# A change to a kernel

A Trainium2 kernel in Tile for eight cores. Each change is traced through the code before it is run; then its result is given, and at the end why.

## The inputs

From the reference program:

~~~python
D_MODEL = 2048
BATCH = 1
SEQ = 512
DEPTH = 1
CHUNK = 64
Q_BLOCK = 128
HEAD_DIM = 128
D_MIX = D_MODEL
D_SB = D_MIX // 2
D_CH = D_MIX - D_SB
N_HEADS_SB = D_SB // HEAD_DIM
N_HEADS_CH = D_CH // HEAD_DIM
LEFT_CHUNKS = 8
BAND = LEFT_CHUNKS + 1
REL_CLIP = 256
N_REL = REL_CLIP + CHUNK
D_IN = 4 * D_SB + 4 * D_CH
NORM_EPS = 1e-6
NEG_BIG = -1e30
kernel_name = "hybrid_stickbreak_chunkband_trunk"
_drawn_inputs = setup_float32
def setup_float32(seed: int = 0) -> dict:
    key = jax.random.key(0)
    ks = jax.random.split(key, 8)
    x = jax.random.normal(ks[0], (BATCH, SEQ, D_MODEL), jnp.float32)
    norm_g = 1.0 + 0.02 * jax.random.normal(ks[1], (DEPTH, D_MODEL), jnp.float32)
    w_in = jax.random.normal(ks[2], (DEPTH, D_MODEL, D_IN), jnp.float32) * D_MODEL ** -0.5
    q_norm_g = 1.0 + 0.02 * jax.random.normal(ks[3], (DEPTH, HEAD_DIM), jnp.float32)
    k_norm_g = 1.0 + 0.02 * jax.random.normal(ks[4], (DEPTH, HEAD_DIM), jnp.float32)
    rel_bias = 0.1 * jax.random.normal(ks[5], (DEPTH, N_HEADS_CH, N_REL), jnp.float32)
    w_out = jax.random.normal(ks[6], (DEPTH, D_MIX, D_MODEL), jnp.float32) * D_MIX ** -0.5
    return {"x": x, "norm_g": norm_g, "w_in": w_in, "q_norm_g": q_norm_g,
            "k_norm_g": k_norm_g, "rel_bias": rel_bias, "w_out": w_out}
def setup_float32(seed=0):
    import zlib
    import numpy as np
    out = dict(_drawn_inputs(seed))
    spreads = {}
    factors = {'norm_g': 6.422, 'q_norm_g': 8.0, 'k_norm_g': 8.0, 'rel_bias': 8.0}
    for name, (base, spread) in spreads.items():
        noise = np.random.default_rng([zlib.crc32(name.encode()), seed]).standard_normal(out[name].shape)
        drawn = base * np.exp(spread * noise) if base else spread * noise
        out[name] = __import__('jax').numpy.asarray(drawn.astype(out[name].dtype))
    for name, factor in factors.items():
        out[name] = (out[name] * factor).astype(out[name].dtype)
    return out
def setup_inputs():
    return {k: jnp.asarray(v).astype(jnp.bfloat16) for k, v in setup_float32(0).items()}
~~~

## The kernel

This version passes the check below.

~~~python
import math
import concourse.bass as bass
from concourse import mybir
from concourse.libnrt import (
    PhysicalAddress,
    get_dma_mask_from_physical,
    logical_to_physical_core_id,
)
BF = mybir.dt.bfloat16
F32 = mybir.dt.float32
F32R = mybir.dt.float32r
ALU = mybir.AluOpType
ACT = mybir.ActivationFunctionType
AX = mybir.AxisListType
ENG = mybir.EngineType
ALL = [list(range(8))]
EPS = 1e-6
SCALE = 128 ** -0.5
NEG = -1e30
QA, KA, VA, GA, QB, KB, VB, GB = range(8)
LOCAL = 6
XCH = [(256 * c, 256) for c in range(3)]
ZOFF = {0: 0, 1: 512, 3: 896, 2: 1024}
def input_shard_spec():
    mesh = ("core_a", "core_b", "hbm")
    return {"rel_bias": (None, mesh, None)}
def kernel(tc, ins, outs):
    nc = tc.nc
    x, w_in, w_out = ins["x"], ins["w_in"], ins["w_out"]
    out = outs[0]
    with (
        tc.sbuf_pool(name="c", bufs=1) as P,
        tc.sbuf_pool(name="rot", bufs=4) as R,
        tc.psum_pool(name="acc", bufs=3) as PA,
        tc.psum_pool(name="tr", bufs=2) as PT,
        tc.psum_pool(name="zz", bufs=1) as PZ,
        tc.tile_pool(name="dram", bufs=1, space=bass.MemoryType.DRAM) as PD,
        tc.manual_schedule(engines={ENG.PE, ENG.Activation, ENG.DVE, ENG.Pool, ENG.SP}),
    ):
        def bank(name):
            return PA.tile([128, 512], F32, name=name, tag="bank")
        def small(name, dt=F32):
            return PT.tile([128, 512], dt, name=name, tag="tr")
        recv_sb = [P.tile([128, 8, 256], BF, name=f"recv_sb{h}") for h in range(2)]
        recv_x = [P.tile([128, 8, n], F32, name=f"recv_x{n}") for n in (193, 129)]
        recv_ch = [P.tile([128, 8, 256], BF, name=f"recv_ch{h}") for h in range(2)]
        fin = [[P.tile([128, 8, 128], BF, name=f"fin{t}{c}") for c in range(2)] for t in range(4)]
        with tc.collective(replica_groups=ALL, shared_outs=[*(r[:] for r in recv_x + recv_sb + recv_ch), *(f[:] for t in fin for f in t)], sems=14) as cc:
            ones_b = P.tile([128, 512], BF, name="ones_b")
            nc.vector.memset(ones_b[:], 1.0)
            ident = P.tile([128, 128], BF, name="ident")
            nc.gpsimd.affine_select(out=ident[:], in_=ones_b[:, :128], pattern=[[1, 128]], compare_op=ALU.is_equal, fill=0.0, base=0, channel_multiplier=-1)
            vecs = P.tile([16, 128], BF, name="vecs")
            xs = P.tile([128, 4, 2048], BF, name="xs")
            xv = x[0].rearrange("(tb p) d -> p tb d", p=128)
            def load_x(eng, c, t0=0, t1=4):
                o, n = XCH[c]
                eng.dma_start(out=xs[:, t0:t1, o:o + n], in_=xv[:, t0:t1, o:o + n])
            load_x(nc.scalar, 0, 0, 2)
            load_x(nc.scalar, 0, 2, 4)
            pid = nc.sync.partition_id()
            nc.scalar.dma_start(out=vecs[0:16, :], in_=ins["norm_g"][0].rearrange("(k p) -> k p", p=128))
            load_x(nc.scalar, 1)
            nc.scalar.preload_act_table_set("natural_log_exp_and_others")
            row = P.tile([1, 768], BF, name="row")
            nc.gpsimd.dma_start(out=row[:, 64:384], in_=ins["rel_bias"][0])
            gqk = P.tile([128, 2], BF, name="gqk")
            for i, g in enumerate(("q_norm_g", "k_norm_g")):
                nc.gpsimd.dma_start(out=gqk[:, i:i + 1], in_=ins[g][0].rearrange("(p o) -> p o", o=1))
            neg_b = P.tile([128, 128], BF, name="neg_b")
            nc.vector.memset(neg_b[:], -1.0)
            cst = P.tile([128, 2], F32, name="cst")
            nc.vector.memset(cst[:, 0:1], EPS)
            nc.vector.memset(cst[:, 1:2], math.log(EPS))
            anti = P.tile([128, 128], BF, name="anti")
            nc.gpsimd.affine_select(out=anti[:], in_=ones_b[:, :128], pattern=[[1, 128]], compare_op=ALU.is_equal, fill=0.0, base=-127, channel_multiplier=1)
            tri = P.tile([128, 128], BF, name="tri")
            nc.gpsimd.affine_select(out=tri[:], in_=neg_b[:], pattern=[[-1, 128]], compare_op=ALU.is_gt, fill=0.0, base=0, channel_multiplier=1)
            ident_r = P.tile([128, 128], F32R, name="ident_r")
            nc.vector.tensor_copy(ident_r[:], ident[:])
            ones_r = P.tile([128, 128], F32R, name="ones_r")
            nc.vector.tensor_copy(ones_r[:], ones_b[:, :128])
            nc.gpsimd.tensor_copy(row[:, 0:64], row[:, 64:128])
            nc.gpsimd.tensor_copy(row[:, 384:768], row[:, 383:384].to_broadcast([1, 384]))
            ext = PD.tile([1, 768], BF, name="ext")
            flip = P.tile([1, 768], BF, name="flip")
            nc.gpsimd.tensor_copy(flip[:], row[:, ::-1])
            nc.gpsimd.dma_start(out=ext[:], in_=flip[:])
            wv = w_in[0].rearrange("(k p) (s h c) -> p k s h c", p=128, s=8, h=8)
            wa = [P.tile([128, 4, 128], BF, name=f"wa{k}") for k in range(LOCAL)]
            wb = {s: P.tile([128, 16, 128], BF, name=f"wb{s}") for s in range(8)}
            xo = [P.tile([128, n], BF, name=f"xo{n}") for n in (384, 256)]
            def load_wa(k, s0=0, s1=4):
                nc.sync.dma_start(out=wa[k][:, s0:s1, :], in_=wv[:, k, s0:s1, bass.ds(pid, 1), :].rearrange("p s o c -> p s (o c)"))
            def load_wb(seg, k0, k1):
                return nc.sync.dma_start(out=wb[seg][:, k0:k1, :], in_=wv[:, k0:k1, seg, bass.ds(pid, 1), :].rearrange("p k o c -> p k (o c)"))
            load_wa(0, 0, 2)
            load_wa(0, 2, 4)
            load_wa(1)
            load_wa(2)
            def load_xo(b):
                o, n = ((768, 384), (1536, 256))[b]
                nc.sync.dma_start(
                    out=xo[b][:],
                    in_=x[0][:, o:o + 2 * n].rearrange("(q p) (g n) -> p q g n", p=128, g=2)[:, bass.ds(pid % 4, 1), bass.ds(pid // 4, 1), :].rearrange("p a b n -> p (a b n)"),
                )
            load_wa(3)
            load_x(nc.sync, 2)
            load_xo(0)
            load_xo(1)
            load_wa(4)
            load_wa(5)
            load_wb(KB, 0, LOCAL)
            load_wb(QB, 0, LOCAL)
            held = [load_wb(KA, 6, 8)]
            load_wb(QA, 6, 9)
            load_wb(KA, 8, 12)
            load_wb(QA, 9, 12)
            load_wb(GA, 6, 12)
            load_wb(VA, 6, 8)
            held.append(load_wb(KA, 12, 14))
            load_wb(KA, 14, 16)
            load_wb(QA, 12, 16)
            load_wb(GA, 12, 16)
            load_wb(VA, 8, 16)
            load_wb(KB, 6, 8)
            load_wb(KB, 8, 16)
            load_wb(QB, LOCAL, 16)
            bias = P.tile([128, 512], BF, name="bias")
            e = ext[:]
            nc.sync.dma_start(out=bias[:], in_=bass.AP(e.tensor, e.offset + 129, [[1, 128], [1, 512]]))
            load_wb(GB, 0, 4)
            load_wb(GB, 4, 16)
            load_wb(VB, 0, 16)
            wo = P.tile([128, 16, 256], BF, name="wo")
            xres = P.tile([128, 4, 256], BF, name="xres")
            wov = w_out[0].rearrange("(k p) (c r n) -> p k c r n", p=128, c=2, r=8)
            xrv = x[0].rearrange("(t p) (c r n) -> p t c r n", p=128, c=2, r=8)
            for dst, src in ((wo, wov), (xres, xrv)):
                for half in range(2):
                    nc.sync.dma_start(
                        out=dst[:, :, half * 128:(half + 1) * 128],
                        in_=src[:, :, half, bass.ds(pid, 1), :].rearrange("p k r n -> p k (r n)"),
                    )
            mm = nc.tensor.matmul
            warm = bank("warm")
            def warm_up(*ns):
                for n in ns:
                    mm(warm[:, :n], lhsT=ones_b[:, :128], rhs=ones_b[:, :n], start=True, stop=True)
            warm_up(512, 512, 512, 512, 192)
            gcol = P.tile([128, 18], F32, name="gcol")
            xg = [P.tile([128, 512], BF, name=f"xg{k}") for k in range(16)]
            pa_ps = PZ.tile([128, 1536], F32, name="pa_ps", tag="z")
            ka_ps, qa_ps, ga_ps = (pa_ps[:, i * 512:(i + 1) * 512] for i in range(3))
            tps = {}
            def x_turn(k, tbs):
                if k not in tps:
                    tps[k] = small(f"tp{k}", BF)
                for tb in tbs:
                    nc.tensor.transpose(tps[k][:, tb * 128:(tb + 1) * 128], xs[:, tb, k * 128:(k + 1) * 128], ident[:])
            def x_scale(k):
                tp = tps[k]
                nc.vector.tensor_scalar(out=xg[k][:], in0=tp[:], scalar1=gcol[:, k:k + 1], scalar2=None, op0=ALU.mult)
            def xpose(k):
                x_turn(k, range(4))
                x_scale(k)
            acc = {KA: ka_ps, QA: qa_ps, GA: ga_ps}
            va_ps = bank("va_ps")
            def v_a(k, tb, w):
                sl = slice(tb * 128, (tb + 1) * 128)
                mm(va_ps[:, sl], lhsT=xg[k][:, sl], rhs=w, start=k == 0 and tb == 0, stop=k == 15, skip_group_check=True)
            def proj_a(k, between=()):
                for seg in (KA, QA, GA):
                    if seg == GA:
                        for b in between:
                            xpose(b)
                    mm(acc[seg], lhsT=wa[k][:, seg, :], rhs=xg[k][:], start=k == 0, stop=False)
                for tb in range(4):
                    v_a(k, tb, wa[k][:, VA, :])
            def proj_b(seg, ks):
                if seg not in acc:
                    acc[seg] = bank(f"acc{seg}")[:]
                for k in ks:
                    mm(acc[seg], lhsT=wb[seg][:, k, :], rhs=xg[k][:], start=k == 0, stop=k == 15)
            x_turn(0, (0, 1))
            gps = warm[:, 0:8].bitcast(BF)
            nc.tensor.transpose(gps, vecs[0:16, :], ident[0:16, 0:16])
            nc.vector.tensor_copy(gcol[:, 0:16], gps)
            x_turn(0, (2, 3))
            x_scale(0)
            xpose(1)
            ssq = P.tile([128, 4, 3], F32, name="ssq")
            xm = [P.tile([128, n], F32, name=f"xm{n}") for n in (193, 129)]
            def square(src, n, dst, name):
                junk = R.tile([128, 640], BF, name=f"junk{name}", tag="junk")
                nc.scalar.activation(out=junk[:, :n], in_=src, func=ACT.Square, accum_out=dst)
            for c in (0, 1, "a", 2, "b"):
                if c in ("a", "b"):
                    i, n = (0, 384) if c == "a" else (1, 256)
                    square(xo[i][:], n, xm[i][:, n // 2:n // 2 + 1], c)
                else:
                    o, n = XCH[c]
                    for tb in range(4):
                        square(xs[:, tb, o:o + n], n, ssq[:, tb, c:c + 1], f"{c}_{tb}")
            rstd = P.tile([128, 4], F32, name="rstd")
            def row_rstd():
                ms = P.tile([128, 2, 4], F32, name="ms")
                nc.vector.tensor_reduce(out=ms[:, 0, :], in_=ssq[:], axis=AX.X, op=ALU.add)
                for r, o in zip(recv_x, (192, 128)):
                    nc.vector.tensor_tensor(out=ms[:, 1, :], in0=r[:, 0:4, o], in1=r[:, 4:8, o], op=ALU.add)
                    nc.vector.tensor_tensor(out=ms[:, 0, :], in0=ms[:, 0, :], in1=ms[:, 1, :], op=ALU.add)
                nc.scalar.activation(out=rstd[:], in_=ms[:, 0, :], func=ACT.Ln, scale=1.0 / 2048, bias=cst[:, 0:1])
                nc.scalar.activation(out=rstd[:], in_=rstd[:], func=ACT.Exp, scale=-0.5)
            proj_a(0)
            xpose(2)
            proj_a(1)
            xpose(3)
            proj_a(2)
            def send_x(b):
                n = (384, 256)[b]
                tpo = small(f"tpo{b}", BF)
                for i in range(n // 128):
                    nc.tensor.transpose(tpo[:, i * 128:(i + 1) * 128], xo[b][:, i * 128:(i + 1) * 128], ident[:])
                own = nc.vector.tensor_copy(xm[b][:, :n // 2].bitcast(BF), tpo[:, :n])
                tc.add_manual_dep(
                    held[b].ins, own.ins.name, mybir.DependencyInfo(mybir.DependencyClass.Sync, mybir.DependencyReason.SCHED_ONLY), reason="the broadcast's turn on the queues"
                )
                cc.remote_dma_broadcast_einops(recv_x[b][:], xm[b][:], remote_sem=cc.sems[12 + b], repeat="R p f -> S p R f")
                cc.wait_inc(cc.sems[12 + b], 16, acquire=[recv_x[b][:]])
            proj_a(3, (4, 5))
            send_x(0)
            proj_a(4)
            proj_a(5)
            nc.vector.tensor_scalar(out=gcol[:, 16:17], in0=gqk[:, 0:1], scalar1=SCALE, scalar2=None, op0=ALU.mult)
            nc.vector.tensor_copy(gcol[:, 17:18], gqk[:, 1:2])
            proj_b(KB, range(2))
            send_x(1)
            proj_b(KB, range(2, LOCAL))
            proj_b(QB, range(LOCAL))
            recv_b = [r[:].rearrange("p r f -> p (r f)").bitcast(BF).rearrange("p (g q f) -> p g q f", g=2, q=4) for r in recv_x]
            for k in range(LOCAL, 16):
                b, g, i = (0, (k - 6) // 3, (k - 6) % 3) if k < 12 else (1, (k - 12) // 2, k % 2)
                nc.vector.tensor_scalar(
                    out=xg[k][:].rearrange("p (q t) -> p q t", q=4), in0=recv_b[b][:, g, :, i * 128:(i + 1) * 128], scalar1=gcol[:, k:k + 1], scalar2=None, op0=ALU.mult
                )
                if k == 12:
                    row_rstd()
            proj_b(KA, range(6, 8))
            proj_b(QA, range(6, 9))
            proj_b(KA, range(8, 12))
            proj_b(QA, range(9, 12))
            proj_b(GA, range(6, 12))
            for k in (6, 7):
                for tb in range(4):
                    v_a(k, tb, wb[VA][:, k, :])
            proj_b(KA, range(12, 16))
            proj_b(QA, range(12, 16))
            diag = P.tile([128, 4, 128], F32R, name="diag")
            for tb in range(4):
                nc.vector.tensor_scalar(out=diag[:, tb, :], in0=ident_r[:], scalar1=rstd[:, tb:tb + 1], scalar2=None, op0=ALU.mult)
            rb_ps = small("rb_ps")
            mm(rb_ps[:], lhsT=ones_r[:], rhs=diag[:].rearrange("p t c -> p (t c)"), start=True, stop=True)
            rstd_b = P.tile([128, 512], F32, name="rstd_b")
            nc.scalar.copy(rstd_b[:], rb_ps[:])
            proj_b(GA, range(12, 16))
            ka = P.tile([128, 512], F32R, name="ka")
            nc.vector.tensor_tensor(out=ka[:], in0=ka_ps, in1=rstd_b[:], op=ALU.mult)
            qa = P.tile([128, 512], F32R, name="qa")
            nc.vector.scalar_tensor_tensor(out=qa[:], in0=qa_ps, scalar=SCALE, in1=rstd_b[:], op0=ALU.mult, op1=ALU.mult)
            va = P.tile([128, 4, 128], BF, name="va")
            def v_a_rest(tb):
                for k in range(8, 16):
                    v_a(k, tb, wb[VA][:, k, :])
            sq, ss, rr, nrm = {}, {}, {}, {}
            def hn_square(seg):
                sq[seg] = P.tile([128, 512], BF, name=f"sq{seg}")
                nc.scalar.activation(out=sq[seg][:], in_=acc[seg][:], func=ACT.Square)
            def hn_sum(seg):
                ss[seg] = small(f"ss{seg}")
                mm(ss[seg][:], lhsT=ones_b[:, :128], rhs=sq[seg][:], start=True, stop=True)
            def hn_mean(seg):
                rr[seg] = P.tile([128, 512], F32, name=f"rr{seg}")
                nc.vector.scalar_tensor_tensor(out=rr[seg][:], in0=ss[seg][:], scalar=1.0 / 128, in1=eps_b[:], op0=ALU.mult, op1=ALU.add)
            def hn_rsqrt(seg):
                nc.scalar.activation(out=rr[seg][:], in_=rr[seg][:], func=ACT.Ln)
                nc.scalar.activation(out=rr[seg][:], in_=rr[seg][:], func=ACT.Exp, scale=-0.5)
            def hn_scale(seg, col):
                nrm[seg] = P.tile([128, 512], F32R, name=f"n{seg}")
                dst = nrm[seg][:]
                if seg == QB:
                    dst = dst.rearrange("p (t c) -> p t c", c=128)[:, :, ::-1]
                nc.vector.scalar_tensor_tensor(
                    out=dst, in0=acc[seg][:].rearrange("p (t c) -> p t c", c=128), scalar=gcol[:, col:col + 1], in1=rr[seg][:].rearrange("p (t c) -> p t c", c=128), op0=ALU.mult, op1=ALU.mult
                ) if seg == QB else nc.vector.scalar_tensor_tensor(
                    out=dst, in0=acc[seg][:], scalar=gcol[:, col:col + 1], in1=rr[seg][:], op0=ALU.mult, op1=ALU.mult
                )
            gl, th, sg = {}, {}, {}
            def gate_scale(seg):
                gl[seg] = P.tile([128, 512], F32, name=f"gl{seg}")
                nc.vector.tensor_tensor(out=gl[seg][:], in0=acc[seg][:], in1=rstd_b[:], op=ALU.mult)
            def gate_tanh(seg):
                th[seg] = P.tile([128, 512], F32, name=f"th{seg}")
                nc.scalar.activation(out=th[seg][:], in_=gl[seg][:], func=ACT.Tanh, scale=0.5)
            def gate_mul(seg):
                sg[seg] = P.tile([128, 512], F32, name=f"sg{seg}")
                nc.vector.scalar_tensor_tensor(out=sg[seg][:], in0=th[seg][:], scalar=1.0, in1=gl[seg][:], op0=ALU.add, op1=ALU.mult)
            X, Y = slice(512, 1280), slice(0, 512)
            az = P.tile([128, 1280], F32, name="az")
            spt = P.tile([128, 1280], BF, name="spt")
            lst = P.tile([128, 1280], F32, name="lst")
            wt = P.tile([128, 1280], BF, name="wt")
            def causal(t, i):
                block = t[:, ZOFF[i]:ZOFF[i] + 128]
                nc.gpsimd.affine_select(out=block, in_=block, pattern=[[1, 128]], compare_op=ALU.is_gt, fill=0.0, base=0, channel_multiplier=-1)
            eps_b = P.tile([128, 512], F32, name="eps_b")
            nc.scalar.activation(out=eps_b[:], in_=rstd_b[:], func=ACT.Ln)
            nc.scalar.activation(out=eps_b[:], in_=eps_b[:], func=ACT.Exp, scale=-2.0, bias=cst[:, 1:2])
            gate_scale(GA)
            for tb in range(4):
                v_a_rest(tb)
            for tb in range(4):
                nc.scalar.activation(out=va[:, tb, :], in_=va_ps[:, tb * 128:(tb + 1) * 128], func=ACT.Copy, scale=rstd[:, tb:tb + 1])
            proj_b(KB, range(6, 8))
            zt = PZ.tile([128, 1536], F32, name="zt", tag="z")
            for i in (3, 1, 2, 0):
                o, n = ZOFF[i], 512 - 128 * i
                mm(zt[:, o:o + n], lhsT=ka[:, i * 128:(i + 1) * 128], rhs=qa[:, i * 128:], start=True, stop=True, skip_group_check=True)
            for sl in (X, Y):
                nc.scalar.activation(out=az[:, sl], in_=zt[:, sl], func=ACT.Abs)
            for sl in (X, Y):
                nc.scalar.activation(out=az[:, sl], in_=az[:, sl], func=ACT.Exp, scale=-1.0)
            for sl in (X, Y):
                nc.scalar.activation(out=az[:, sl], in_=az[:, sl], func=ACT.Ln, bias=1.0)
            proj_b(KB, range(8, 16))
            hn_square(KB)
            for sl in (X, Y):
                nc.vector.scalar_tensor_tensor(out=spt[:, sl], in0=zt[:, sl], scalar=0.0, in1=az[:, sl], op0=ALU.max, op1=ALU.add)
            for i in (3, 1, 2, 0):
                causal(spt, i)
            for sl in (X, Y):
                nc.vector.scalar_tensor_tensor(out=lst[:, sl], in0=zt[:, sl], scalar=0.0, in1=az[:, sl], op0=ALU.min, op1=ALU.subtract)
            proj_b(QB, range(LOCAL, 16))
            hn_sum(KB)
            hn_mean(KB)
            hn_square(QB)
            hn_rsqrt(KB)
            proj_b(GB, range(5))
            hn_sum(QB)
            hn_mean(QB)
            hn_rsqrt(QB)
            for i in (3, 1, 2, 0):
                o, n = ZOFF[i], 512 - 128 * i
                for j in range(i, 4):
                    oj = ZOFF[j]
                    mm(zt[:, o + (j - i) * 128:o + n], lhsT=(tri if j == i else neg_b)[:, :128], rhs=spt[:, oj:oj + 512 - 128 * j], start=j == i, stop=j == 3, skip_group_check=True)
            hn_scale(KB, 17)
            nc.vector.memset(bias[64:128, 448:512], NEG)
            nc.vector.tensor_tensor(out=lst[:, Y], in0=zt[:, Y], in1=lst[:, Y], op=ALU.add)
            hn_scale(QB, 16)
            nc.vector.tensor_tensor(out=lst[:, X], in0=zt[:, X], in1=lst[:, X], op=ALU.add)
            nc.scalar.preload_act_table_set("exp_and_others")
            for sl in (Y, X):
                nc.scalar.activation(out=wt[:, sl], in_=lst[:, sl], func=ACT.Exp)
            for i in (0, 3, 1, 2):
                causal(wt, i)
            gate_tanh(GA)
            proj_b(GB, range(5, 16))
            kn, qn = nrm[KB], nrm[QB]
            s01, s2, s3 = small("s01"), small("s2"), bank("s3")
            sct = {0: s01[:, 0:128], 1: s01[:, 128:384], 2: s2[:, 0:384], 3: s3[:]}
            def scores(tb):
                mm(sct[tb], lhsT=qn[:, tb * 128:(tb + 1) * 128], rhs=kn[:, :(tb + 1) * 128], start=True, stop=True, skip_group_check=True)
            ps, neg, nmax, den = {}, {}, {}, {}
            def row_max(tb):
                neg[tb] = P.tile([128, 128 * (tb + 1)], F32, name=f"neg{tb}")
                nmax[tb] = P.tile([128, 1], F32, name=f"nmax{tb}")
                nc.vector.tensor_tensor_reduce(
                    out=neg[tb][:], in0=sct[tb], in1=bias[:, (3 - tb) * 128:], scale=-1.0, scalar=3e38, op0=ALU.add, op1=ALU.min, accum_out=nmax[tb][:]
                )
            def row_exp(tb):
                ps[tb] = P.tile([128, 128 * (tb + 1)], BF, name=f"p{tb}")
                den[tb] = P.tile([128, 1], F32, name=f"den{tb}")
                nc.scalar.activation(out=ps[tb][:], in_=neg[tb][:], func=ACT.Exp, scale=-1.0, bias=nmax[tb][:], accum_out=den[tb][:])
            def row_div(*tbs):
                for tb in tbs:
                    nc.vector.reciprocal(den[tb][:], den[tb][:])
                for tb in tbs:
                    nc.vector.tensor_scalar(out=ps[tb][:], in0=ps[tb][:], scalar1=den[tb][:], scalar2=None, op0=ALU.mult)
            scores(0)
            scores(1)
            scores(2)
            scores(3)
            vb = [P.tile([128, 128], BF, name=f"vb{tb}") for tb in range(4)]
            vps = {}
            def v_mm(tb, k0=0, k1=16):
                if k0 == 0:
                    vps[tb] = bank(f"vb_ps{tb}")
                for k in range(k0, k1):
                    mm(vps[tb][:, :128], lhsT=xg[k][:, tb * 128:(tb + 1) * 128], rhs=wb[VB][:, k, :], start=k == 0, stop=k == 15)
            def v_evac(tb):
                nc.scalar.activation(out=vb[tb][:], in_=vps[tb][:, :128], func=ACT.Copy, scale=rstd[:, tb:tb + 1])
            def v_proj(tb):
                v_mm(tb)
                v_evac(tb)
            for tb in (1, 0, 3):
                row_max(tb)
            gate_scale(GB)
            gate_mul(GA)
            v_mm(0)
            ya = PZ.tile([128, 1536], F32, name="ya", tag="z")
            for i in range(4):
                mm(ya[:, i * 128:512], lhsT=va[:, i, :], rhs=wt[:, ZOFF[i]:ZOFF[i] + 512 - 128 * i], start=i == 0, stop=i == 3, skip_group_check=True)
            row_exp(1)
            row_exp(0)
            v_evac(0)
            gate_tanh(GB)
            def mix_a(h):
                sl = slice(h * 256, (h + 1) * 256)
                mixa = P.tile([128, 256], BF, name=f"mixa{h}")
                nc.vector.scalar_tensor_tensor(out=mixa[:], in0=ya[:, sl], scalar=0.5, in1=sg[GA][:, sl], op0=ALU.mult, op1=ALU.mult)
                cc.remote_dma_broadcast_einops(recv_sb[h][:], mixa[:], remote_sem=cc.sems[h], repeat="R p f -> S p R f")
                cc.wait_inc(cc.sems[h], 16, acquire=[recv_sb[h][:]])
            mix_a(0)
            row_max(2)
            row_exp(3)
            row_exp(2)
            row_div(1, 0)
            pT = {}
            def p_xpose(tb):
                tp = small(f"ptp{tb}")
                n = 128 * (tb + 1)
                for sb in range(tb + 1):
                    mm(tp[:, sb * 128:(sb + 1) * 128], lhsT=ps[tb][:, sb * 128:(sb + 1) * 128], rhs=anti[:], start=sb == 0, stop=True, skip_group_check=True)
                q = P.tile([128, n], BF, name=f"pT{tb}")
                if tb == 2:
                    nc.vector.tensor_copy(q[:], tp[:, :n])
                else:
                    nc.scalar.copy(q[:], tp[:, :n])
                pT[tb] = q
            def mix_b(h):
                yps = yz[:, h * 512:h * 512 + 256]
                for tb in (2 * h, 2 * h + 1):
                    for sb in range(tb + 1):
                        o = tb % 2 * 128
                        mm(yps[:, o:o + 128], lhsT=vb[sb][:], rhs=pT[tb][:, sb * 128:(sb + 1) * 128], start=o == 0 and sb == 0, stop=sb == tb, skip_group_check=True)
                mb = P.tile([128, 256], BF, name=f"mb{h}")
                nc.vector.scalar_tensor_tensor(out=mb[:], in0=yps, scalar=0.5, in1=sg[GB][:, h * 256:(h + 1) * 256], op0=ALU.mult, op1=ALU.mult)
                cc.remote_dma_broadcast_einops(recv_ch[h][:], mb[:], remote_sem=cc.sems[2 + h], repeat="R p f -> S p R f")
                cc.wait_inc(cc.sems[2 + h], 16, acquire=[recv_ch[h][:]])
            ops = {}
            def out_a(tb, c, r0=0, r1=8):
                if r0 == 0:
                    ops[tb, c] = (small if c else bank)(f"o_ps{tb}{c}")
                o = tb % 2 * 128
                for r in range(r0, r1):
                    mm(ops[tb, c][:, :128], lhsT=recv_sb[tb // 2][:, r, o:o + 128], rhs=wo[:, r, c * 128:(c + 1) * 128], start=r == 0, stop=False)
            def out_b(tb, c):
                o = tb % 2 * 128
                for r in range(8):
                    mm(ops[tb, c][:, :128], lhsT=recv_ch[tb // 2][:, r, o:o + 128], rhs=wo[:, 8 + r, c * 128:(c + 1) * 128], start=False, stop=r == 7)
                nc.vector.tensor_tensor(out=fin[tb][c][:, 0, :], in0=ops[tb, c][:, :128], in1=xres[:, tb, c * 128:(c + 1) * 128], op=ALU.add)
            mix_a(1)
            yz = PZ.tile([128, 1536], F32, name="yz", tag="z")
            gate_mul(GB)
            row_div(2, 3)
            v_proj(1)
            v_mm(2)
            p_xpose(1)
            p_xpose(0)
            v_evac(2)
            v_mm(3, 0, 12)
            mix_b(0)
            v_mm(3, 12, 16)
            v_evac(3)
            p_xpose(2)
            p_xpose(3)
            out_a(0, 0)
            mix_b(1)
            out_a(0, 1)
            out_a(1, 0)
            out_a(1, 1)
            out_a(2, 0, 0, 4)
            for tb in range(4):
                for c in range(2):
                    if tb >= 2:
                        out_a(tb, c, 4 if (tb, c) == (2, 0) else 0)
                    out_b(tb, c)
            for arm in tc.SwitchCoreId([ENG.Pool], n=128):
                def phys(rank):
                    return logical_to_physical_core_id(arm.logical - arm.logical % 8 + rank, arm.node_id_4)
                me = arm.logical % 8
                dst = phys(0)
                if me:
                    pa = PhysicalAddress.from_phys(dst, node_id=arm.node_id_4)
                    for t in range(4):
                        for c in range(2):
                            cc.remote_dma(
                                fin[t][c][:, me, :], fin[t][c][:, 0, :], remote_sem=cc.sems[4 + 2 * t + c],
                                pid=pa.pnc, routing_id=pa.rid, dma_engine_mask=get_dma_mask_from_physical(phys(me), dst),
                            )
                else:
                    inc = sum(bin(get_dma_mask_from_physical(phys(r), dst)).count("1") for r in range(1, 8))
                    for t in range(4):
                        for c in range(2):
                            cc.wait_inc(cc.sems[4 + 2 * t + c], inc, acquire=[fin[t][c][:]])
            with tc.If(pid == 0):
                for t in range(4):
                    for c in range(2):
                        nc.sync.dma_start(out=out[0, t * 128:(t + 1) * 128, c * 1024:(c + 1) * 1024], in_=fin[t][c][:].rearrange("p r n -> p (r n)"))
~~~

## The check

Each version is built for the chip and then run in the instruction-level simulator with its race detector on. The run must end, and the outputs must be finite and agree with the reference within bounds. A version can fail by a data race, a semaphore race, a deadlock, NaN or inf, wrong values, a read of memory that it has not written, or a refusal by the build. The simulator fills memory that was never written with NaN and refuses most reads of bytes that still belong to an earlier tile. Tile gives a tile its slot at its first write; tiles of one tag take their slots in the order in which the code first writes them, while other ready work may be reordered; a deadlock over slots is found when the kernel is built.

## Change 1, to the kernel above

~~~diff
--- before.py
+++ after.py
@@ -44,8 +44,12 @@
         recv_sb = [P.tile([128, 8, 256], BF, name=f"recv_sb{h}") for h in range(2)]
         recv_x = [P.tile([128, 8, n], F32, name=f"recv_x{n}") for n in (193, 129)]
         recv_ch = [P.tile([128, 8, 256], BF, name=f"recv_ch{h}") for h in range(2)]
-        fin = [[P.tile([128, 8, 128], BF, name=f"fin{t}{c}") for c in range(2)] for t in range(4)]
-        with tc.collective(replica_groups=ALL, shared_outs=[*(r[:] for r in recv_x + recv_sb + recv_ch), *(f[:] for t in fin for f in t)], sems=14) as cc:
+        fin = {}
+        for t in range(4):
+            for c, h, n in ((0, 1, 128), (1, 2, 64)) if t < 3 else ((0, 1, 128), (1, 1, 64), (2, 1, 64)):
+                fin[t, c] = P.tile([128, h, 8, n], BF, name=f"fin{t}{c}")
+        pieces = sorted(fin)
+        with tc.collective(replica_groups=ALL, shared_outs=[*(r[:] for r in recv_x + recv_sb + recv_ch), *(f[:] for f in fin.values())], sems=6 + len(fin)) as cc:
             ones_b = P.tile([128, 512], BF, name="ones_b")
             nc.vector.memset(ones_b[:], 1.0)
             ident = P.tile([128, 128], BF, name="ident")
@@ -134,14 +138,12 @@
             load_wb(VB, 0, 16)
             wo = P.tile([128, 16, 256], BF, name="wo")
             xres = P.tile([128, 4, 256], BF, name="xres")
-            wov = w_out[0].rearrange("(k p) (c r n) -> p k c r n", p=128, c=2, r=8)
-            xrv = x[0].rearrange("(t p) (c r n) -> p t c r n", p=128, c=2, r=8)
+            wov = w_out[0].rearrange("(k p) m -> p k m", p=128)
+            xrv = x[0].rearrange("(t p) m -> p t m", p=128)
             for dst, src in ((wo, wov), (xres, xrv)):
-                for half in range(2):
-                    nc.sync.dma_start(
-                        out=dst[:, :, half * 128:(half + 1) * 128],
-                        in_=src[:, :, half, bass.ds(pid, 1), :].rearrange("p k r n -> p k (r n)"),
-                    )
+                for o, m0, n in ((0, 0, 128), (128, 1024, 64), (192, 1536, 64)):
+                    run = src[:, :, m0:m0 + 8 * n].rearrange("p k (r n) -> p k r n", r=8)
+                    nc.sync.dma_start(out=dst[:, :, o:o + n], in_=run[:, :, bass.ds(pid, 1), :].rearrange("p k r n -> p k (r n)"))
             mm = nc.tensor.matmul
             warm = bank("warm")
             def warm_up(*ns):
@@ -225,8 +227,8 @@
                 tc.add_manual_dep(
                     held[b].ins, own.ins.name, mybir.DependencyInfo(mybir.DependencyClass.Sync, mybir.DependencyReason.SCHED_ONLY), reason="the broadcast's turn on the queues"
                 )
-                cc.remote_dma_broadcast_einops(recv_x[b][:], xm[b][:], remote_sem=cc.sems[12 + b], repeat="R p f -> S p R f")
-                cc.wait_inc(cc.sems[12 + b], 16, acquire=[recv_x[b][:]])
+                cc.remote_dma_broadcast_einops(recv_x[b][:], xm[b][:], remote_sem=cc.sems[4 + b], repeat="R p f -> S p R f")
+                cc.wait_inc(cc.sems[4 + b], 16, acquire=[recv_x[b][:]])
             proj_a(3, (4, 5))
             send_x(0)
             proj_a(4)
@@ -448,17 +450,21 @@
                 cc.remote_dma_broadcast_einops(recv_ch[h][:], mb[:], remote_sem=cc.sems[2 + h], repeat="R p f -> S p R f")
                 cc.wait_inc(cc.sems[2 + h], 16, acquire=[recv_ch[h][:]])
             ops = {}
+            def cols(tb, c):
+                return ((0, 128), (128, 128) if tb < 3 else (128, 64), (192, 64))[c]
             def out_a(tb, c, r0=0, r1=8):
+                o, n = cols(tb, c)
                 if r0 == 0:
-                    ops[tb, c] = (small if c else bank)(f"o_ps{tb}{c}")
-                o = tb % 2 * 128
+                    ops[tb, c] = (small if c == 1 else bank)(f"o_ps{tb}{c}")
                 for r in range(r0, r1):
-                    mm(ops[tb, c][:, :128], lhsT=recv_sb[tb // 2][:, r, o:o + 128], rhs=wo[:, r, c * 128:(c + 1) * 128], start=r == 0, stop=False)
+                    mm(ops[tb, c][:, :n], lhsT=recv_sb[tb // 2][:, r, tb % 2 * 128:][:, :128], rhs=wo[:, r, o:o + n], start=r == 0, stop=False)
             def out_b(tb, c):
-                o = tb % 2 * 128
+                o, n = cols(tb, c)
                 for r in range(8):
-                    mm(ops[tb, c][:, :128], lhsT=recv_ch[tb // 2][:, r, o:o + 128], rhs=wo[:, 8 + r, c * 128:(c + 1) * 128], start=False, stop=r == 7)
-                nc.vector.tensor_tensor(out=fin[tb][c][:, 0, :], in0=ops[tb, c][:, :128], in1=xres[:, tb, c * 128:(c + 1) * 128], op=ALU.add)
+                    mm(ops[tb, c][:, :n], lhsT=recv_ch[tb // 2][:, r, tb % 2 * 128:][:, :128], rhs=wo[:, 8 + r, o:o + n], start=False, stop=r == 7)
+                h = fin[tb, c].shape[1]
+                split = lambda a: a.rearrange("p (h n) -> p h n", h=h)
+                nc.vector.tensor_tensor(out=fin[tb, c][:, :, 0, :], in0=split(ops[tb, c][:, :n]), in1=split(xres[:, tb, o:o + n]), op=ALU.add)
             mix_a(1)
             yz = PZ.tile([128, 1536], F32, name="yz", tag="z")
             gate_mul(GB)
@@ -480,11 +486,10 @@
             out_a(1, 0)
             out_a(1, 1)
             out_a(2, 0, 0, 4)
-            for tb in range(4):
-                for c in range(2):
-                    if tb >= 2:
-                        out_a(tb, c, 4 if (tb, c) == (2, 0) else 0)
-                    out_b(tb, c)
+            for tb, c in pieces:
+                if tb >= 2:
+                    out_a(tb, c, 4 if (tb, c) == (2, 0) else 0)
+                out_b(tb, c)
             for arm in tc.SwitchCoreId([ENG.Pool], n=128):
                 def phys(rank):
                     return logical_to_physical_core_id(arm.logical - arm.logical % 8 + rank, arm.node_id_4)
@@ -492,18 +497,17 @@
                 dst = phys(0)
                 if me:
                     pa = PhysicalAddress.from_phys(dst, node_id=arm.node_id_4)
-                    for t in range(4):
-                        for c in range(2):
-                            cc.remote_dma(
-                                fin[t][c][:, me, :], fin[t][c][:, 0, :], remote_sem=cc.sems[4 + 2 * t + c],
-                                pid=pa.pnc, routing_id=pa.rid, dma_engine_mask=get_dma_mask_from_physical(phys(me), dst),
-                            )
+                    for i, p in enumerate(pieces):
+                        cc.remote_dma(
+                            fin[p][:, :, me, :], fin[p][:, :, 0, :], remote_sem=cc.sems[6 + i],
+                            pid=pa.pnc, routing_id=pa.rid, dma_engine_mask=get_dma_mask_from_physical(phys(me), dst),
+                        )
                 else:
                     inc = sum(bin(get_dma_mask_from_physical(phys(r), dst)).count("1") for r in range(1, 8))
-                    for t in range(4):
-                        for c in range(2):
-                            cc.wait_inc(cc.sems[4 + 2 * t + c], inc, acquire=[fin[t][c][:]])
+                    for i, p in enumerate(pieces):
+                        cc.wait_inc(cc.sems[6 + i], inc, acquire=[fin[p][:]])
             with tc.If(pid == 0):
-                for t in range(4):
-                    for c in range(2):
-                        nc.sync.dma_start(out=out[0, t * 128:(t + 1) * 128, c * 1024:(c + 1) * 1024], in_=fin[t][c][:].rearrange("p r n -> p (r n)"))
+                for t, c in pieces:
+                    m0 = (0, 1024, 1536)[c]
+                    row = fin[t, c][:].rearrange("p h r n -> p (h r n)")
+                    nc.sync.dma_start(out=out[0, t * 128:(t + 1) * 128, m0:m0 + row.shape[1]], in_=row)
~~~

### Trace

1. The hunks in order.
 - `fin` becomes a dict of 4-D tiles `[128, h, 8, n]`. `pieces = sorted(fin)`, `shared_outs` and `sems=6 + len(fin)` change with it.
 - The loads of `wo` and `xres` go from two column halves to three runs `(0,0,128)`, `(128,1024,64)`, `(192,1536,64)`.
 - `send_x` moves from `cc.sems[12 + b]` to `cc.sems[4 + b]`.
 - `cols`, `out_a` and `out_b` take widths from a table. Tag "bank" serves c=0 and c=2, and tag "tr" serves c=1. The add writes a split view.
 - The final loop runs over `pieces`.
 - `remote_dma` and `wait_inc` use `cc.sems[6 + i]`, and `remote_dma` takes 3-D slices.
 - The output DMAs write `m0 : m0 + row.shape[1]`.

2. Keys and sizes of `fin`. For t=0,1,2 the keys are (t,0) with h=1, n=128 and (t,1) with h=2, n=64. For t=3 they are (3,0) with h=1, n=128, then (3,1) and (3,2) with h=1, n=64. That makes 9 pieces, sorted (0,0),(0,1),(1,0),(1,1),(2,0),(2,1),(3,0),(3,1),(3,2). Bytes per partition are 2048 for h*n=128 and 1024 for each of the last two, in all 7*2048 + 2*1024 = 16384. Eight tiles of 2048 gave 16384 before, so SBUF does not grow. Names `fin00` to `fin32` are distinct.

3. Semaphore indices. `sems=6 + 9` is 15, indices 0 to 14. `mix_a` uses 0,1; `mix_b` uses 2,3; `send_x` uses 4,5; pieces use 6 to 14. Could an old fin index meet `send_x`? The fin lines now read `cc.sems[6 + i]` with i at least 0 on both sender and receiver, so 4 and 5 have one user each. Both sides enumerate the same `pieces`, so piece (3,2) is 14 on every rank. Fifteen is far below the 256 per core.

4. Weight columns. In run (128, 1024, 64), `src[:, :, 1024:1536]` is split r=8, n=64, and `bass.ds(pid, 1)` picks columns 1024 + 64*pid onward into `dst[:, :, 128:192]`. Run 3 gives 1536 + 64*pid in 192:256; run 1 gives 128*pid in 0:128. All 256 columns of `wo` and `xres` are written. The merge `(r n)` has r of size 1, so it is legal. Each DMA has the 128 partitions outermost, with 16 or 4 rows of 128 bytes or more. For a 64-column `wo` run that is 2048 runs over 16 engines, 128 each, well under the 65,535 that the Trainium skill's DMA page allows.

5. Matmul operands. `recv_sb[tb // 2][:, r, tb % 2 * 128:][:, :128]` for tb=3 is columns 128 to 255, and for tb=2 it is 0 to 127, the same bytes as before. `rhs=wo[:, r, o:o + n]` for (0,1) is 128:256, which two DMAs write; both are recorded writers of those bytes, so Tile places waits for both. For (3,1) it is 128:192 and for (3,2) 192:256. The `out_b` rows are `8 + r`, up to 15, inside 16.

6. PSUM slots. "bank" has three slots, "tr" two and "z" three banks, eight in all as before. New order on "bank" after `vb_ps3`: o_ps00, o_ps10, o_ps20, o_ps30, o_ps32. Does o_ps32 wait on something behind it? It takes the slot of o_ps10, whose last reader is the DVE add in `out_b(1,0)`, emitted before `out_a(3,2)`. o_ps30 takes the slot of o_ps00, released by `out_b(0,0)`. On "tr": o_ps01, o_ps11, o_ps21, o_ps31; each waits on the add two before it. No wait points forward, so the slots form no cycle.

7. Accumulation. Each ops tile is a full `[128, 512]` F32 bank. Its first matmul has `start=r == 0`, and no second group lives there at the same time. (2,0) is opened by `out_a(2, 0, 0, 4)` and continued from r=4 with start false; other groups issued between them sit in other banks. Piece (3,2) runs r 0 to 7 in `out_a` with start once, then `out_b` ends with stop at r=7. The TensorE write and DVE read of one bank are ordered through the tile.

8. The add. For (0,1), h=2: out `fin[0, 1][:, :, 0, :]` is [128,2,64] with row step 512 elements; in0 is 128 fp32 columns seen as (2,64); in1 is `xres[:, 0, 128:256]` as (2,64). Element (1,j) pairs PSUM column 64+j with `xres` column 192+j, both output column 1536 + 64*pid + j. One input is PSUM and one SBUF, which the Trainium skill's PSUM page permits (at most one tensor input from PSUM), and the output is SBUF. With h=1 the view is (1,128) or (1,64). The lambda is used in the same call, so `h` is not stale.

9. Remote copies. For me=3 and (0,1), the source is h-rows at elements 0:64 and 512:576, the destination 192:256 and 704:768. Do the seven senders and rank 0's own add touch common bytes? Slot r covers 64r to 64r+63 and 512+64r to 512+64r+63, disjoint over r, although their bounding spans overlap. Would overlapping spans alone be taken for a race? The kernel already has interleaved column pieces landing independently: `load_x(nc.scalar, 1)` and `load_x(nc.sync, 2)` fill strided columns of the one `xs`. Disjoint strided bytes therefore stand. The partition is dim 0 on both sides, and the later step of 512 stays inside a 1024-element row.

10. Counts at rank 0. Each sender posts the popcount of its mask once per piece, and `inc` sums ranks 1 to 7, independent of piece shape. Each semaphore is used once, so no earlier increment can fill it. The sender's read of slot 0 follows its DVE add by the tracked tile. Descriptor pairs for an h=2 piece are 256 instead of 128; over all pieces 3*384 + 3*128 = 1536 against 1024, a modest rise.

11. Output. `row` is `(h r n)`: 1024 wide for c=0 and for c=1 with t<3, 512 for (3,1) and (3,2). For (0,1) element h*512 + r*64 + n lands at 1024 + h*512 + r*64 + n, matching step 8. For t=3 the ranges are 0:1024, 1024:1536 and 1536:2048, so every output byte is written once. Each read follows `acquire=[fin[p][:]]`, and slot 0 follows the local add. Rebinding the name `row` comes after its last use as the bias tile, and no nested function reads it. The new kernel-level `t`, `c`, `h`, `n` are all rebound or passed as parameters wherever they are used.

12. Weighing. Indices, column mapping, semaphore totals and slots all close. The riskiest new access is the strided `remote_dma` for h=2 into interleaved slots of one tile, closed by `fin[p][:, :, me, :]` naming bytes no other rank names, and by one semaphore per piece. What stays unshown is whether the remote call takes a 3-D pattern; nothing printed forbids it. The forecast is that the version passes.

Verdict before the run: it passes the check (chance of passing: 88 in 100).

### Result

The version was refused by the build.

~~~text
AssertionError: expected contiguous dims after the partition dim: ap=[[1024, 128], [512, 2], [1, 64]]
~~~

## Trying a fix

The build refuses an access pattern of 128 partitions with row step 1024, then two runs of 64 elements 512 apart. Change 1 brings it about: a two-run piece of `fin` is `P.tile([128, h, 8, n])` with h=2 and n=64, so its row is 2*8*64 = 1024 and h steps 8*64 = 512. Both operands of `cc.remote_dma`, `fin[p][:, :, me, :]` and `fin[p][:, :, 0, :]`, have that gap; with h=1 nothing is split. Step 12 left open whether the call takes such a pattern. A repair can make each rank's slot one run. Rank outermost, `[128, 8, h * n]`, does so with one copy and one semaphore per piece; only the local output DMAs then have to sort the columns.

~~~diff
--- before.py
+++ after.py
@@ -48,5 +48,5 @@
         for t in range(4):
             for c, h, n in ((0, 1, 128), (1, 2, 64)) if t < 3 else ((0, 1, 128), (1, 1, 64), (2, 1, 64)):
-                fin[t, c] = P.tile([128, h, 8, n], BF, name=f"fin{t}{c}")
+                fin[t, c] = P.tile([128, 8, h * n], BF, name=f"fin{t}{c}")
         pieces = sorted(fin)
         with tc.collective(replica_groups=ALL, shared_outs=[*(r[:] for r in recv_x + recv_sb + recv_ch), *(f[:] for f in fin.values())], sems=6 + len(fin)) as cc:
@@ -463,7 +463,5 @@
                 for r in range(8):
                     mm(ops[tb, c][:, :n], lhsT=recv_ch[tb // 2][:, r, tb % 2 * 128:][:, :128], rhs=wo[:, 8 + r, o:o + n], start=False, stop=r == 7)
-                h = fin[tb, c].shape[1]
-                split = lambda a: a.rearrange("p (h n) -> p h n", h=h)
-                nc.vector.tensor_tensor(out=fin[tb, c][:, :, 0, :], in0=split(ops[tb, c][:, :n]), in1=split(xres[:, tb, o:o + n]), op=ALU.add)
+                nc.vector.tensor_tensor(out=fin[tb, c][:, 0, :], in0=ops[tb, c][:, :n], in1=xres[:, tb, o:o + n], op=ALU.add)
             mix_a(1)
             yz = PZ.tile([128, 1536], F32, name="yz", tag="z")
@@ -500,5 +498,5 @@
                     for i, p in enumerate(pieces):
                         cc.remote_dma(
-                            fin[p][:, :, me, :], fin[p][:, :, 0, :], remote_sem=cc.sems[6 + i],
+                            fin[p][:, me, :], fin[p][:, 0, :], remote_sem=cc.sems[6 + i],
                             pid=pa.pnc, routing_id=pa.rid, dma_engine_mask=get_dma_mask_from_physical(phys(me), dst),
                         )
@@ -509,5 +507,8 @@
             with tc.If(pid == 0):
                 for t, c in pieces:
-                    m0 = (0, 1024, 1536)[c]
-                    row = fin[t, c][:].rearrange("p h r n -> p (h r n)")
-                    nc.sync.dma_start(out=out[0, t * 128:(t + 1) * 128, m0:m0 + row.shape[1]], in_=row)
+                    h = 2 if c == 1 and t < 3 else 1
+                    runs = fin[t, c][:].rearrange("p r (h n) -> p h r n", h=h)
+                    w = 8 * runs.shape[3]
+                    for j in range(h):
+                        m0 = (0, 1024, 1536)[c] + j * w
+                        nc.sync.dma_start(out=out[0, t * 128:(t + 1) * 128, m0:m0 + w].rearrange("p (r n) -> p r n", r=8), in_=runs[:, j, :, :])
~~~

Every remote operand becomes 128 or 64 adjacent elements per partition, the form that passed before change 1. Tile bytes, semaphores and counts stay. Element h*64 + n of rank r goes to output column 1024 + 512*h + 64*r + n, and all 2048 columns are covered once. The new risk is the strided read in twelve output DMAs, three dimensions each; a second fault hidden behind the assertion, in the 15 semaphores or the new slot order, weighs somewhat more. Chance of passing: 88 in 100.

The patched version passed the check.

The run confirms that the build takes the rank-outermost `fin` and that the twelve output DMAs put every column right in the simulator; the patched version was not run on a chip. The patch cures the fault for the check. It gives up the nine output DMAs of one adjacent run per row. There are now twelve, and the try calls the read strided in all of them, which is too wide: only the six for the pieces with h=2 read eight runs of 64 elements, 128 apart. The other six read adjacent elements, and each of the twelve writes one adjacent stretch of 512 or 1024 output columns per row.

## Why change 1 failed

The rule that decides the case comes from the message: an operand's dims after the partition dim must be contiguous.

The message names no call. The rule is not one for every operand: the local `load_x` writes strided columns of `xs`, and the DVE reads four separated runs through `recv_b[b][:, g, :, i * 128:(i + 1) * 128]`, both in the version that passes. That leaves the remote call. An h=1 piece fits the rule, so (0,1) is likely the first to break it.

Before the change each slot was `fin[t][c][:, me, :]`, with the rank as the only dim in front of the columns.

On a chip. The build refuses this version, so no program exists and nothing reaches a chip.

The trace in hindsight. Step 9 went wrong. It worked out the exact shape, "h-rows at elements 0:64 and 512:576", and tested it for disjoint bytes and for a later step that stays inside the row, but not for contiguous dims. Its support was `load_x`, an ordinary local DMA, which says nothing about what `cc.remote_dma` accepts.

Step 12 did raise whether the remote call takes such a pattern, then dismissed it with "nothing printed forbids it" and forecast a pass. That took a missing rule as permission.

The printed code held a sign. The remote call of the kernel before the change sent one run of 128 elements per partition, and the broadcasts send whole tiles such as `mixa[:]`. A remote operand with a gap inside the partition was new here.

Step 10's count, one posting per piece, fits the refused version and the patched version alike, since each still sends a piece with one call. The other counts, 16384 bytes of `fin`, 15 semaphores and, for the refused version, 1536 descriptor pairs against 1024, recount correctly.

Step 6 is loose on tag "tr": o_ps01 and o_ps11 follow `ptp2` and `ptp3`, so they wait on the copies out of those tiles and not on an add; only o_ps21 and o_ps31 wait on the add two before. The conclusion holds, since those copies also come earlier in the code.

To carry over. When a change alters the shape or the slice of an operand of `cc.remote_dma`, write out the operand's [step, count] pairs and check that the dims after the partition merge into one run. If they do not, put the sliced dimension directly after the partition and leave the reordering to a local DMA.
